# Re-scheduling of the MLA layer: rotary-key banks, split query projection, and the hand-over from the first head group to the second key/value phase

A Trainium2 kernel in raw Bass for eight cores, reviewed for correctness before it was run.

## The reference

~~~python
import jax, jax.numpy as jnp
from jax import lax
import numpy as np
D_MODEL = 1024
BATCH = 16
SEQ = 2048
DEPTH = 2
CHUNK = 64
Q_BLOCK = 128
N_MIXERS = 2
N_RET_LAYERS = (DEPTH + 1) // 2
N_MLA_LAYERS = DEPTH // 2
RMS_EPS = 1e-6
ROPE_THETA = 10000.0
RET_HEADS = D_MODEL // 256
RET_QK_DIM = 256
RET_V_DIM = 2 * D_MODEL // RET_HEADS
RET_GAMMA_BASE = -5.0
MLA_HEADS = D_MODEL // 128
MLA_Q_RANK = 384
MLA_KV_RANK = D_MODEL // 4
MLA_NOPE_DIM = 128
MLA_ROPE_DIM = 64
MLA_V_DIM = 128
MLA_QK_DIM = MLA_NOPE_DIM + MLA_ROPE_DIM
MASK_VALUE = -1e30
FFN_DIM = 2816
CONV_WIDTH = 3
kernel_name = "hybrid_retention_mla_convffn_trunk"
def rms_norm(x, gain):
    xf = x.astype(jnp.float32)
    y = xf * lax.rsqrt(jnp.mean(xf * xf, axis=-1, keepdims=True) + RMS_EPS)
    return (y * gain.astype(jnp.float32)).astype(x.dtype)
def rope(x, pos):
    half = x.shape[-1] // 2
    inv_freq = ROPE_THETA ** (-jnp.arange(half, dtype=jnp.float32) / half)
    ang = pos.astype(jnp.float32)[:, None] * inv_freq[None, :]
    cos = jnp.cos(ang)[None, :, None, :]
    sin = jnp.sin(ang)[None, :, None, :]
    xf = x.astype(jnp.float32)
    x1, x2 = xf[..., :half], xf[..., half:]
    return jnp.concatenate([x1 * cos - x2 * sin, x2 * cos + x1 * sin], axis=-1).astype(x.dtype)
def retention_mixer(h, w_in, gn_gain, w_out):
    B, S, _ = h.shape
    H, dk, dv = RET_HEADS, RET_QK_DIM, RET_V_DIM
    proj = h @ w_in
    q, k, v, g = jnp.split(proj, [H * dk, 2 * H * dk, 2 * H * dk + H * dv], axis=-1)
    pos = jnp.arange(S)
    q = rope(q.reshape(B, S, H, dk), pos)
    k = rope(k.reshape(B, S, H, dk), pos) * (dk ** -0.5)
    v = v.reshape(B, S, H, dv)
    n_chunks = S // CHUNK
    def to_chunks(t):
        return t.reshape(B, n_chunks, CHUNK, H, t.shape[-1]).transpose(1, 0, 3, 2, 4)
    log_gamma = jnp.log1p(-jnp.exp2(RET_GAMMA_BASE - jnp.arange(H, dtype=jnp.float32)))
    idx = jnp.arange(CHUNK, dtype=jnp.float32)
    intra_decay = jnp.exp(log_gamma[:, None, None] * jnp.abs(idx[:, None] - idx[None, :]))
    q_decay = jnp.exp(log_gamma[:, None] * (idx + 1.0))[:, :, None]
    k_decay = jnp.exp(log_gamma[:, None] * (CHUNK - 1.0 - idx))[:, :, None]
    chunk_decay = jnp.exp(log_gamma * CHUNK)[:, None, None]
    def step(state, qkv):
        qc, kc, vc = qkv
        scores = jnp.einsum('bhid,bhjd->bhij', qc, kc) * intra_decay
        inner = jnp.einsum('bhij,bhjv->bhiv', scores, vc)
        cross = jnp.einsum('bhid,bhdv->bhiv', qc * q_decay, state)
        state = state * chunk_decay + jnp.einsum('bhjd,bhjv->bhdv', kc * k_decay, vc)
        return state, inner + cross
    state0 = jnp.zeros((B, H, dk, dv), jnp.float32)
    _, out = lax.scan(step, state0, (to_chunks(q), to_chunks(k), to_chunks(v)))
    out = out.transpose(1, 0, 3, 2, 4).reshape(B, S, H, dv)
    out = rms_norm(out, gn_gain).astype(h.dtype)
    out = out.reshape(B, S, H * dv) * jax.nn.silu(g)
    return out @ w_out
def mla_mixer(h, w_in, q_norm_g, w_qb, kv_norm_g, w_kvb, q_head_g, k_head_g, w_out):
    B, S, _ = h.shape
    H = MLA_HEADS
    proj = h @ w_in
    c_q, c_kv, k_rope = jnp.split(proj, [MLA_Q_RANK, MLA_Q_RANK + MLA_KV_RANK], axis=-1)
    q = (rms_norm(c_q, q_norm_g) @ w_qb).reshape(B, S, H, MLA_QK_DIM)
    kv = (rms_norm(c_kv, kv_norm_g) @ w_kvb).reshape(B, S, H, MLA_NOPE_DIM + MLA_V_DIM)
    k_nope, v = kv[..., :MLA_NOPE_DIM], kv[..., MLA_NOPE_DIM:]
    k_rope = jnp.broadcast_to(k_rope[:, :, None, :], (B, S, H, MLA_ROPE_DIM))
    k = jnp.concatenate([k_nope, k_rope], axis=-1)
    q = rms_norm(q, q_head_g)
    k = rms_norm(k, k_head_g)
    pos = jnp.arange(S)
    q = jnp.concatenate([q[..., :MLA_NOPE_DIM], rope(q[..., MLA_NOPE_DIM:], pos)], axis=-1)
    k = jnp.concatenate([k[..., :MLA_NOPE_DIM], rope(k[..., MLA_NOPE_DIM:], pos)], axis=-1)
    q = q * (MLA_QK_DIM ** -0.5)
    chunk_id = jnp.arange(S) // CHUNK
    outs = []
    for blk in range(S // Q_BLOCK):
        start, stop = blk * Q_BLOCK, (blk + 1) * Q_BLOCK
        logits = jnp.einsum('bqhd,bkhd->bhqk', q[:, start:stop], k[:, :stop]).astype(jnp.float32)
        mask = chunk_id[None, :stop] <= chunk_id[start:stop, None]
        logits = jnp.where(mask, logits, MASK_VALUE)
        p = jax.nn.softmax(logits, axis=-1).astype(v.dtype)
        outs.append(jnp.einsum('bhqk,bkhd->bqhd', p, v[:, :stop]))
    o = jnp.concatenate(outs, axis=1).reshape(B, S, H * MLA_V_DIM)
    return o @ w_out
def conv_ffn(h, w_in, conv_w, conv_b, w_out):
    a, g = jnp.split(h @ w_in, 2, axis=-1)
    g = lax.conv_general_dilated(
        g, conv_w[:, None, :], window_strides=(1,), padding=[(CONV_WIDTH - 1, 0)],
        dimension_numbers=('NWC', 'WIO', 'NWC'), feature_group_count=FFN_DIM) + conv_b
    return (jax.nn.silu(g) * a) @ w_out
def setup_inputs(seed: int = 0) -> dict:
    key = jax.random.key(seed)
    ks = jax.random.split(key, 20)
    def dense(k, lead, fan_in, fan_out):
        return jax.random.normal(k, (lead, fan_in, fan_out), jnp.float32) * (fan_in ** -0.5)
    def gain(k, shape):
        return 1.0 + 0.01 * jax.random.normal(k, shape, jnp.float32)
    R, M, L = N_RET_LAYERS, N_MLA_LAYERS, DEPTH
    ret_in_width = 2 * RET_HEADS * RET_QK_DIM + 2 * RET_HEADS * RET_V_DIM
    mla_in_width = MLA_Q_RANK + MLA_KV_RANK + MLA_ROPE_DIM
    return {
        "x": jax.random.normal(ks[0], (BATCH, SEQ, D_MODEL), jnp.float32),
        "ret_norm": gain(ks[1], (R, D_MODEL)),
        "ret_w_in": dense(ks[2], R, D_MODEL, ret_in_width),
        "ret_gn": gain(ks[3], (R, RET_HEADS, RET_V_DIM)),
        "ret_w_out": dense(ks[4], R, RET_HEADS * RET_V_DIM, D_MODEL),
        "mla_norm": gain(ks[5], (M, D_MODEL)),
        "mla_w_in": dense(ks[6], M, D_MODEL, mla_in_width),
        "mla_q_norm": gain(ks[7], (M, MLA_Q_RANK)),
        "mla_w_qb": dense(ks[8], M, MLA_Q_RANK, MLA_HEADS * MLA_QK_DIM),
        "mla_kv_norm": gain(ks[9], (M, MLA_KV_RANK)),
        "mla_w_kvb": dense(ks[10], M, MLA_KV_RANK, MLA_HEADS * (MLA_NOPE_DIM + MLA_V_DIM)),
        "mla_q_head_norm": gain(ks[11], (M, MLA_QK_DIM)),
        "mla_k_head_norm": gain(ks[12], (M, MLA_QK_DIM)),
        "mla_w_out": dense(ks[13], M, MLA_HEADS * MLA_V_DIM, D_MODEL),
        "ffn_norm": gain(ks[14], (L, D_MODEL)),
        "ffn_w_in": dense(ks[15], L, D_MODEL, 2 * FFN_DIM),
        "ffn_conv_w": jax.random.normal(ks[16], (L, CONV_WIDTH, FFN_DIM), jnp.float32) * (CONV_WIDTH ** -0.5),
        "ffn_conv_b": 0.01 * jax.random.normal(ks[17], (L, FFN_DIM), jnp.float32),
        "ffn_w_out": dense(ks[18], L, FFN_DIM, D_MODEL),
    }
def reference(x, ret_norm, ret_w_in, ret_gn, ret_w_out, mla_norm, mla_w_in, mla_q_norm, mla_w_qb,
              mla_kv_norm, mla_w_kvb, mla_q_head_norm, mla_k_head_norm, mla_w_out,
              ffn_norm, ffn_w_in, ffn_conv_w, ffn_conv_b, ffn_w_out):
    for i in range(DEPTH):
        j = i // N_MIXERS
        if i % N_MIXERS == 0:
            x = x + retention_mixer(rms_norm(x, ret_norm[j]), ret_w_in[j], ret_gn[j], ret_w_out[j])
        else:
            x = x + mla_mixer(rms_norm(x, mla_norm[j]), mla_w_in[j], mla_q_norm[j], mla_w_qb[j],
                              mla_kv_norm[j], mla_w_kvb[j], mla_q_head_norm[j], mla_k_head_norm[j],
                              mla_w_out[j])
        x = x + conv_ffn(rms_norm(x, ffn_norm[i]), ffn_w_in[i], ffn_conv_w[i], ffn_conv_b[i], ffn_w_out[i])
    return x
~~~

## The kernel before

This version passed the check below.

Parts that the change does not touch are left out, as marked.

~~~python
import numpy as np
from contextlib import ExitStack
import concourse.bass as bass
import concourse.mybir as mybir
from concourse.bass_utils import run_bass_kernel_spmd
F32 = mybir.dt.float32
BF16 = mybir.dt.bfloat16
AF = mybir.ActivationFunctionType
ALU = mybir.AluOpType
D = 1024
S = 2048
NC8 = 8
EPS = 1e-6
THETA = 10000.0
FFN = 2816
NF = FFN // 128
RING = 8
SLOT = 2048
def _kt(w):
    K, C = w.shape
    return np.ascontiguousarray(w.reshape(K // 128, 128, C).transpose(1, 0, 2))
def _col(v):
# ... lines 23 to 99 left out
P_RETN, P_RETGN, P_MLAN, P_QN, P_KVN, P_QHN, P_QHR, P_KHN, P_KHR, P_FFNN, P_CW, P_CB = (
    0, 8, 24, 32, 35, 37, 38, 39, 40, 41, 57, 57 + 132)
P_KDEC = 57 + 132 + 44
NPRM = P_KDEC + 16
GAM = [1.0 - 2.0 ** (-5.0 - h) for h in range(4)]
# ... lines 105 to 163 left out
class KB:
    def __init__(self, nc, es):
# ... lines 166 to 168 left out
        for e in self.eng:
            self.semh[e] = es.enter_context(nc.semaphore('sem_' + e))
# ... lines 171 to 217 left out
    def dma(self, e, chan, out, in_, reads=(), writes=(), after=(), **kw):
        if chan not in self.dcnt:
            self.dcnt[chan] = 0
            self.semh[chan] = self.es.enter_context(self.nc.semaphore('d_' + chan))
# ... lines 222 to 262 left out
def build_program(nseq=2, layers=('ret', 'ffn0', 'mla', 'ffn1')):
    nc = bass.Bass("TRN2", target_bir_lowering=False)
    widx, wtot = weight_index()
    xin = nc.dram_tensor("xin", [nseq, 4, 4, 128, 2, 512], F32, kind="ExternalInput").ap()
    wts = nc.dram_tensor("wts", [wtot], F32, kind="ExternalInput").ap()
    prm_d = nc.dram_tensor("prm", [128, NPRM], F32, kind="ExternalInput").ap()
    rrope_d = nc.dram_tensor("rrope", [4, 128, 2, 512], F32, kind="ExternalInput").ap()
    mrope_d = nc.dram_tensor("mrope", [128, 2, S], F32, kind="ExternalInput").ap()
    ptab_d = nc.dram_tensor("ptab", [4, 128, 512], F32, kind="ExternalInput").ap()
    etab_d = nc.dram_tensor("etab", [4, 128, 512], F32, kind="ExternalInput").ap()
    misc_d = nc.dram_tensor("misc", [128, 768], F32, kind="ExternalInput").ap()
    xout = nc.dram_tensor("xout", [nseq, 4, 4, 128, 2, 512], F32, kind="ExternalOutput").ap()
    with ExitStack() as es:
        kb = KB(nc, es)
        def sb(name, shape, dt):
            return es.enter_context(nc.sbuf_tensor(name, shape, dt))
# ... lines 279 to 293 left out
        psum = es.enter_context(nc.psum_tensor("psum", [128, 8, 512], F32))
# ... lines 295 to 340 left out
        def COPY(out, in_, reads, writes):
            return kb.op('dve', lambda e: e.tensor_copy(out=out, in_=in_), reads, writes)
        def bank(i):
            return psum[:, i, :], pb[i]
        def rms_rstd(ps_ap, ps_buf, nfeat, out, outb):
# ... lines 346 to 351 left out
        class Norm:
            def __init__(self, gcol):
                self.gcol = gcol; self.hb = [[None] * 8 for _ in range(4)]; self.sqs = {}
            def sq(self, ti, half, off, eng='act'):
# ... lines 356 to 364 left out
                self.sqs[ti, half] = (v, b)
            def sums(self, ti, bi):
                ps, psb = bank(bi)
                for c in range(8):
# ... lines 369 to 476 left out
        def ret_layer(N, nxt, first):
# ... lines 478 to 488 left out
            AB = ar.tensor("r_ab", [128, 2, 4, 512], F32, 89)
# ... lines 490 to 492 left out
            P = ar.tensor("r_P", [128, 4, 512], BF16, 93)
# ... lines 494 to 497 left out
            W = {}
# ... lines 499 to 507 left out
            def rotate(h, it, nm, dst, dstb, ab):
# ... lines 509 to 515 left out
                A = AB[:, k, 0:2, :]; B = AB[:, k, 2:4, :]
# ... lines 517 to 520 left out
            def vblocks(h, it, rot):
                for tb in range(it * 4, it * 4 + 4):
# ... lines 523 to 528 left out
                    ACT(vt[:, tb, :], pv, AF.Copy, [pvb], [vb[tb]])
            def turn(h, it, ktokb):
                for pair in range(2):
                    bi = rotp(); pt_, ptb_ = bank(bi)
# ... lines 533 to 541 left out
            def state(h, it, ktokb, sstb, stbb):
                g512 = float(GAM[h] ** 512)
                for c in range(2):
                    bi = rotp(); ps, psb = bank(bi)
                    for b in range(4):
                        MM(ps, ktok[:, it % 2, b, c * 128:(c + 1) * 128], vt[:, it * 4 + b, :], b == 0, b == 3,
# ... lines 548 to 551 left out
                    elif it == 1:
                        STT(sst[:, c, :], sst[:, c, :], g512, ps, ALU.mult, ALU.add, [sstb, psb], [sstb])
                        ACT(stb[:, 1, c, :], sst[:, c, :], AF.Copy, [sstb], [stbb[1]])
                    else:
                        STT(stb[:, 2, c, :], sst[:, c, :], g512, ps, ALU.mult, ALU.add, [sstb, psb], [stbb[2]])
            def gates(h, it, groups, banks):
                for gc in groups:
                    w, wbf = W[h, 'ga' if gc < 2 else 'gb']
                    pg, pgb = bank(banks[gc])
                    for c in range(8):
                        MM(pg, w[:, c, (gc % 2) * 128:(gc % 2 + 1) * 128], hT[:, it, c, :], c == 0, c == 7,
                           [wbf, hb[it][c]], [pgb], signal=(c == 7))
                    evs.append(lambda pg=pg, pgb=pgb, gc=gc: ACT(sg[:, gc, :], pg, AF.Silu, [pgb], [sgb[gc]]))
            evs = []
            def flush_gates():
# ... lines 567 to 571 left out
            if first:
# ... lines 573 to 576 left out
                load(0, ['oa', 'ob'], after=xb[2][6:7])
                nsq(0); N.sums(0, 6); N.scale(0)
            else:
                load(0, ['q', 'k', 'va', 'vb', 'ga', 'gb', 'oa', 'ob'])
            for h in range(4):
# ... lines 582 to 585 left out
                if h:
                    load_rt(0); load_rt(1)
                    for it in range(4):
                        q(it); ypop(1); k_(it); ypop(1)
                        if it < 2:
                            load_rt(it + 2)
                else:
                    if first:
                        nsq(1)
                    q(0)
                    if first:
                        N.sums(1, 7); N.scale(1)
                    k_(0); load_rt(2)
                    q(1); k_(1); load_rt(3)
                    vblocks(0, 0, rotv); vblocks(0, 1, rotv)
                    nsq(2)
                    if not first:
                        gates(0, 0, [0, 1], gb0)
                    N.sums(2, 0)
                    nsq(3)
                    flush_gates()
                    N.scale(2)
                    q(2)
                    N.sums(3, 4); N.scale(3)
                    k_(2); vblocks(0, 2, rotv)
                    q(3); k_(3); vblocks(0, 3, rotv)
# ... lines 612 to 620 left out
                sstb = ar.buf('r_sst', 97, 4)
                tn = lambda it: turn(h, it, ktokb)
                stt = lambda it: state(h, it, ktokb, sstb, stbb)
                if h == 0:
# ... lines 625 to 632 left out
                    tn(2); stt(1); stt(2)
                else:
                    vblocks(h, 0, rotp); tn(0); vblocks(h, 1, rotp); stt(0); tn(1)
                    vblocks(h, 2, rotp); stt(1); tn(2); vblocks(h, 3, rotp); stt(2)
                if h < 3:
                    load(h + 1, ['va', 'vb'])
                else:
                    wpre(['f0i%d' % i for i in range(4)])
                sqnb = [ar.buf('r_sqn%d' % i, 89 + i, 1) for i in range(4)]
                Pb = [ar.buf('r_P%d' % i, 93 + i, 1) for i in range(4)]
                tgb = [ar.buf('r_tg%d' % i, 97 + 2 * i, 2) for i in range(4)]
                for it in range(4):
                    g = h * 4 + it
                    def scores(r):
                        N_ = 512 - 128 * r
                        ps, psb = bank(4 + r % 2)
                        for c in range(2):
                            MM(ps[:, 0:N_], kT[:, it, c, r * 128:(r + 1) * 128], qT[:, it, c, 128 * r:512], c == 0, c == 1,
# ... lines 651 to 653 left out
                    def values(r):
                        c0 = 128 * r
                        for vc in range(4):
                            MM(psum[:, vc, c0:512], vt[:, it * 4 + r, vc * 128:(vc + 1) * 128], P[:, r, 0:512 - c0],
                               it == 0 and r == 0, r == 3, [vb[it * 4 + r], Pb[r]], [pb[vc]], signal=(vc == 3))
                    scores(0); scores(1)
                    if h == 3 and it == 3 and nxt is not None:
                        nxt.scale(0, range(4, 8))
                    if h == 3 and it >= 2 and nxt is not None:
                        nxt.sq(it - 2, 0, 32); nxt.sq(it - 2, 1, 36)
                    if it > 0:
                        for vc in range(4):
                            for c in range(2):
                                MM(psum[:, vc, :], stb[:, it - 1, c, vc * 128:(vc + 1) * 128], qT[:, it, c, :], c == 0, False,
                                   [stbb[it - 1], qb[it]], [pb[vc]], signal=(c == 1))
                    values(0); scores(2); values(1); scores(3)
                    ypop(2)
                    if h == 3 and it >= 2 and nxt is not None:
                        nxt.sums(it - 2, roty())
                    values(2); values(3)
                    nx = tiles[g + 1] if g + 1 < 16 else None
                    gbk = {0: 4, 1: 5, 2: 1, 3: 2}
                    for vc in range(4):
                        ACT(sqn[:, vc, :], psum[:, vc, :], AF.Square, [pb[vc]], [sqnb[vc]])
                        gcol = P_RETGN + h * 4 + vc
                        STT(tg[:, vc, :], psum[:, vc, :], prm[:, gcol:gcol + 1], sg[:, vc, :], ALU.mult, ALU.mult,
                            [pb[vc], prmb, sgb[vc]], [tgb[vc]])
                    if nx:
                        gates(nx[0], nx[1], [0, 1], gbk)
                    ypop(2)
                    pss, pssb = bank(0)
                    MM(pss, ones[:], et[:], True, False, [etb, onesb], [pssb], signal=False)
                    for vc in range(4):
                        MM(pss, ones[:], sqn[:, vc, :], False, vc == 3, [sqnb[vc], onesb], [pssb], signal=(vc == 3))
                    ACT(rstd[:], pss, AF.Ln, [pssb], [rstdb], scale=1.0 / 512)
                    ACT(rstd[:], rstd[:], AF.Exp, [rstdb], [rstdb], scale=-0.5)
                    if h == 3 and it == 3 and nxt is not None:
                        ypop(2)
                        nxt.scale(1, range(0, 4))
# ... lines 693 to 701 left out
                    if it == 2:
                        if h < 3:
                            load(h + 1, ['ga', 'gb'])
                        else:
                            wpre(['f0i4', 'f0i5'])
                            if nxt is not None:
                                nxt.scale(0, range(0, 4))
                    def ychunk(rot, d, h, it):
                        w, wbf = W[h, 'oa' if d < 4 else 'ob']
                        py, pyb = bank(rot())
                        for vc in range(4):
                            MM(py, w[:, vc, (d % 4) * 128:(d % 4 + 1) * 128], u[:, vc, :], vc == 0, vc == 3,
                               [wbf, ub], [pyb], signal=(vc == 3))
                        x_add(d, it, py, pyb, True)
                    pendx[it] += 8
                    for d in range(8):
                        todo.append(lambda rot, d=d, h=h, it=it, f=ychunk: f(rot, d, h, it))
            return todo
        def mla_layer(N, nxt):
# ... lines 721 to 725 left out
            cqnA = ar.tensor("m_cqn", [128, 2, 3, 512], BF16, 40); cqnB = ar.tensor("m_cqn", [128, 2, 3, 512], BF16, 8)
            cq = lambda tt: cqnA[:, tt] if tt < 2 else cqnB[:, tt - 2]
            cqb = [ar.buf('m_cq0', 40, 3), ar.buf('m_cq1', 43, 3), None, None]
            ckvn = ar.tensor("m_ckvn", [128, 4, 2, 512], BF16, 0); ckb = [None] * 4
            xg = ar.tensor("m_xg", [128, 512], BF16, 14)
# ... lines 731 to 742 left out
            onT = ar.tensor("m_on", [128, 4, 4, 512], BF16, 80.5); onb = [[None] * 4 for _ in range(4)]
            sqq = ar.tensor("m_sqq", [128, 3, 512], BF16, 96.5)
            P = ar.tensor("m_P", [128, 3, 512], BF16, 99.5)
            sqk = ar.tensor("m_sqk", [128, 5, 512], BF16, 99.5)
            otok = ar.tensor("m_ot", [128, 2, 4, 128], BF16, 102.5)
            rsq = ar.tensor("m_rsq", [128, 2, 512], F32, 36)
            def load_rope(it):
                kb.dma('sp', 'mrope', mrope[:], mrope_d[:, :, it * 512:(it + 1) * 512], writes=[mropeb])
            for a in range(2):
                z = KrT[64:128, 0, :] if a == 0 else KrT[0:64, 1, :]
                kb.op('dve', lambda e, z=z: e.memset(z, 0.0), writes=krb[a])
            TT(gqk[:], prm[:, P_QHN:P_QHN + 1], prm[:, P_KHN:P_KHN + 1], ALU.mult, [prmb], [gqkb])
            wi = [wload('mi%d' % i, slot(i)) for i in range(3)]
            wq = [wload('mq0', slot(7))]
            wkn, wknb = wload('mkn', slot(3)); wv, wvb = wload('mv', slot(4))
            load_rope(0)
            def proj(tt, fcs):
                for fc in fcs:
                    w, wbf = wi[fc // 2]; col = (fc % 2) * 128
                    for c in range(8):
                        MM(psum[:, fc, :], w[:, c, col:col + 128], hT[:, tt, c, :], c == 0, c == 7,
                           [wbf, hb[tt][c]], [pb[fc]], signal=(c == 7))
            def q_norm(tt):
                pss, pssb = bank(6)
                for k in range(3):
                    MM(pss, ones[:], sq3[:, k, :], k == 0, k == 2, [sq3b, onesb], [pssb], signal=(k == 2))
                rms_rstd(pss, pssb, 384, rstd, rstdb)
                if tt >= 2:
                    cqb[tt] = ar.buf('m_cq%d' % tt, 8 + 3 * (tt - 2), 3)
                for k in range(3):
                    STT(cq(tt)[:, k, :], psum[:, k, :], prm[:, P_QN + k:P_QN + k + 1], rstd[:], ALU.mult, ALU.mult,
                        [pb[k], prmb, rstdb], [cqb[tt]])
            def kv_norm(tt):
                pss, pssb = bank(7)
                for k in range(2):
                    MM(pss, ones[:], sq3[:, 3 + k, :], k == 0, k == 1, [sq3c, onesb], [pssb], signal=(k == 1))
                rms_rstd(pss, pssb, 256, rstd2, rstd2b)
                ckb[tt] = ar.buf('m_ck%d' % tt, 2 * tt, 2)
                for k in range(2):
                    STT(ckvn[:, tt, k, :], psum[:, 3 + k, :], prm[:, P_KVN + k:P_KVN + k + 1], rstd2[:], ALU.mult, ALU.mult,
                        [pb[3 + k], prmb, rstd2b], [ckb[tt]])
            def k_rope(tt):
                ts = slice(tt * 512, (tt + 1) * 512)
                pr, prb = bank(7)
                for b in range(4):
                    MM(pr[:, b:b + 1], sqkr[:, b * 128:(b + 1) * 128], blocks[:, 0:1], True, True, [sqkrb, onesb], [prb],
                       signal=(b == 3))
                COPY(ssr[:, tt * 4:tt * 4 + 4], pr[:, 0:4], [prb], [ssrb])
                pr, prb = bank(6)
                MM(pr, rotb[:], xg[:], True, True, [constb, xgb[0]], [prb])
                TT(t12[:, 0, :], xg[:], mrope[:, 0, :], ALU.mult, [xgb[0], mropeb], [tb_[0]])
                TT(t12[:, 1, :], pr, mrope[:, 1, :], ALU.mult, [prb, mropeb], [tb_[1]])
                if tt < 3:
                    load_rope(tt + 1)
                TT(KrT[0:64, 0, ts], t12[0:64, 0, :], t12[0:64, 1, :], ALU.add, tb_, [krb[0][tt]])
                TT(KrT[64:128, 1, ts], t12[64:128, 0, :], t12[64:128, 1, :], ALU.add, tb_, [krb[1][tt]])
            xgb = [None]
            xg1 = ar.tensor("m_xg", [128, 512], BF16, 68); xg0 = xg; xg = xg1; xgb[0] = ar.buf('m_xg', 68, 1)
            for tt in range(4):
                if tt == 0:
                    N.sq(2, 0, 80.5); N.sq(2, 1, 84.5)
                proj(tt, range(0, 3))
                ACT(sq3[:, 0:3, :], psum[:, 0:3, :], AF.Square, [pb[0], pb[1], pb[2]], [sq3b])
                proj(tt, [3])
                if tt > 0:
                    k_rope(tt - 1)
                q_norm(tt)
                if tt < 2:
                    N.sums(2 + tt, 6)
                proj(tt, [4, 5])
                if tt < 2:
                    N.scale(2 + tt)
                ACT(sq3[:, 3:5, :], psum[:, 3:5, :], AF.Square, [pb[3], pb[4]], [sq3c])
                ACT(sqkr[:], psum[:, 5, :], AF.Square, [pb[5]], [sqkrb])
                ACT(xg[:], psum[:, 5, :], AF.Identity, [pb[5], prmb], [xgb[0]], scale=prm[:, P_KHR:P_KHR + 1])
                if tt == 0:
                    N.sq(3, 0, 80.5); N.sq(3, 1, 84.5)
                kv_norm(tt)
            k_rope(3)
            xg = xg0; xgb[0] = ar.buf('m_xg', 14, 1)
            vb = [ar.buf('m_v%d' % i, 55 + i * 65 / 64, 65 / 64) for i in range(16)]
            qnb = [[ar.buf('m_qn%d_%d' % (i, a), 71.5 + 2 * i + a, 1) for a in range(2)] for i in range(3)]
            qrb = [ar.buf('m_qr%d' % i, 77.5 + i, 1) for i in range(3)]
            onb = [[ar.buf('m_on%d_%d' % (a, i), 80.5 + 4 * i + a, 1) for i in range(4)] for a in range(4)]
            sqqb = [ar.buf('m_sqq%d' % a, 96.5 + a, 1) for a in range(2)]; sqrb = ar.buf('m_sqr', 98.5, 1)
            rsqa = [ar.buf('m_rsq%d' % a, 36 + 2 * a, 2) for a in range(2)]
            rsqh = [[Buf('m_rsqh%d%d' % (a, r)) for r in range(2)] for a in range(2)]
            for a in range(2):
                for r in range(2):
                    kb.handoff(rsqh[a][r], [rsqa[a]])
            kb.op('dve', lambda e: e.memset(Vt[:, :, :, 128:129], 1.0), writes=vb)
            roty = Rot([5, 6, 7]); wq.extend([wload('mq%d' % (i + 1), slot(i)) for i in range(3)])
            rot3 = Rot([2, 3, 4]); held = []
            def rots():
                b = rot3()
                while b in held:
                    b = rot3()
                return b
            order = [(0, 3), (0, 0), (0, 2), (0, 1), (1, 0), (1, 1), (1, 2), (1, 3)]
            units = [(G, p, it) for G in range(2) for p, it in order]
            steps = [(n, hh, jb) for n in range(16) for hh in range(2) for jb in range(4 * units[n][2] + 4)]
            stages = []; todo = []; fins = []; later = []
            made = [0]; clock = [0]
            def qchain(n):
                G, p, it = units[n]
                s = n % 3
                def project():
                    load_rope(it)
                    w, wbf = wq[G * 2 + p]
                    for j in range(3):
                        for c in range(3):
                            MM(psum[:, 5 + j, :], w[:, c, j * 128:(j + 1) * 128], cq(it)[:, c, :], c == 0, c == 2,
                               [wbf, cqb[it]], [pb[5 + j]], signal=(c == 2))
                    later.append(lambda: ACT(sqq[:, 2, :], psum[:, 7, :], AF.Square, [pb[7]], [sqrb]))
                def square(a):
                    later.append(lambda: ACT(sqq[:, a, :], psum[:, 5 + a, :], AF.Square, [pb[5 + a]], [sqqb[a]]))
                def sums():
                    bi = rots(); held.insert(0, bi)
                    ps, psb = bank(bi)
                    for a in range(2):
                        MM(ps, halves[:, a, :], sqq[:, a, :], a == 0, False, [sqqb[a], onesb], [psb], signal=False)
                    MM(ps, blocks[:], sqq[:, 2, :], False, True, [sqrb, onesb], [psb])
                    def log():
                        held.remove(bi)
                        ACT(rstd[:], ps, AF.Ln, [psb], [rstdb], bias=EPS, scale=1.0 / 192)
                    later.append(log)
                def root():
                    def fn():
                        ACT(rstd[:], rstd[:], AF.Exp, [rstdb], [rstdb], scale=-0.5)
                        for a in range(2):
                            for r in range(2):
                                kb.dma('sp', 'rs%d%d' % (a, r), rsq[64 * r:64 * r + 64, a, :], rstd[64 * a:64 * a + 64, :],
                                       reads=[rstdb], writes=[rsqh[a][r]])
                    later.append(fn)
                def scale_r():
                    STT(xg0[:], psum[:, 7, :], prm[:, P_QHR:P_QHR + 1], rstd[:], ALU.mult, ALU.mult,
                        [pb[7], prmb, rstdb], [xgb[0]])
                def scale_n(a):
                    STT(Qn[:, s, a, :], psum[:, 5 + a, :], gqk[:], rsq[:, a, :], ALU.mult, ALU.mult,
                        [pb[5 + a], gqkb] + rsqh[a], [qnb[s][a]])
                def turn():
                    MM(psum[:, 7, :], rotb[:], xg0[:], True, True, [constb, xgb[0]], [pb[7]])
                def rope():
                    PTT(rsq[:, 0, :], xg0[:], mrope[:, 0, :], ALU.mult, [xgb[0], mropeb], rsqh[0])
                    TT(rsq[:, 1, :], psum[:, 7, :], mrope[:, 1, :], ALU.mult, [pb[7], mropeb], rsqh[1])
                    PTT(Qr[:, s, :], rsq[:, 0, :], rsq[:, 1, :], ALU.add, rsqh[0] + rsqh[1], [qrb[s]])
                    made[0] = n + 1
                    if n == 15:
                        for a in range(2):
                            for r in range(2):
                                kb.handoff(rsqa[a], [rsqh[a][r]])
                        ring_i[0] += 7
                        wpre(['f1i%d' % i for i in range(6)])
                none = lambda: None
                stages.extend([project, lambda: square(0), lambda: square(1), sums, root, none, scale_r, turn, none,
                               lambda: scale_n(0), lambda: scale_n(1), rope])
            def run_later():
                fs = later[:]
                later.clear()
                for f in fs:
                    f()
            def tick():
                clock[0] += 1
                if fins and fins[0][0] <= clock[0]:
                    fins.pop(0)[1](None)
                elif stages:
                    stages.pop(0)()
                elif todo:
                    todo.pop(0)(roty)
            def need(n):
                while made[0] <= n:
                    stages.pop(0)()
                    run_later()
            def out_chunk(rot, it, d):
                py, pyb = bank(rot())
                for hl in range(4):
                    MM(py, wos[0][:, hl, d * 128:(d + 1) * 128], onT[:, it, hl, :], hl == 0, hl == 3,
                       wos[1] + [onb[hl][it]], [pyb], signal=(hl == 3))
                x_add(d, it, py, pyb, True)
            def kv(G):
                pssk, psskb = bank(1)
                sqkb = [ar.buf('m_sqk%d' % i, 99.5 + i, 1) for i in range(5)]
                begun = []
                rot4 = Rot([2, 3, 4, 0])
                def rotp():
                    b = rot4()
                    while b in held:
                        b = rot4()
                    return b
                prev = []
                for i in range(16):
                    for _ in range(2):
                        if todo:
                            todo.pop(0)(roty)
                    if i >= 1 and not begun and not todo:
                        qchain(8 * G)
                        begun.append(1)
                    if begun:
                        tick()
                    hl, tt = i // 4, i % 4
                    h = 4 * G + hl
                    ts = slice(tt * 512, (tt + 1) * 512)
                    pk, pkb = bank(rotp())
                    for c in range(2):
                        MM(pk, wkn[:, c, h * 128:(h + 1) * 128], ckvn[:, tt, c, :], c == 0, c == 1, [wknb, ckb[tt]], [pkb],
                           signal=(c == 1))
                    if G == 0:
                        knb[hl][tt] = ar.buf('m_kn%d_%d' % (hl, tt), 16 + 4 * hl + tt, 1)
                    COPY(KnT[:, hl, ts], pk, [pkb], [knb[hl][tt]])
                    run_later()
                    pv, pvb = bank(rotp())
                    for c in range(2):
                        MM(pv, ckvn[:, i // 4, c, (i % 4) * 128:(i % 4 + 1) * 128], wv[:, c, G * 512:(G + 1) * 512], c == 0, c == 1,
                           [wvb, ckb[i // 4]], [pvb], signal=(c == 1))
                    pv4 = pv.rearrange("p (a b) -> p a b", a=4)
                    ACT(Vt[:, i, :, 0:128], pv4, AF.Copy, [pvb], [vb[i]])
                    k = i % 5
                    if i % 2 == 0 and i < 13:
                        PTT(sqk[:, k, :], KnT[:, hl, ts], KnT[:, hl, ts], ALU.mult, [knb[hl][tt]], [sqkb[k]])
                    else:
                        ACT(sqk[:, k, :], KnT[:, hl, ts], AF.Square, [knb[hl][tt]], [sqkb[k]])
                    def tiny(hl=hl, tt=tt, k=k):
                        for b in range(4):
                            col = (tt * 4 + b) * 4 + hl
                            MM(pssk[:, col:col + 1], sqk[:, k, b * 128:(b + 1) * 128], ones[:, 0:1], True, True,
                               [sqkb[k], onesb], [psskb], signal=(b == 3))
                    prev.append(tiny)
                    if i > 2:
                        prev.pop(0)()
                while prev:
                    prev.pop(0)()
                TT(rstdk[:], pssk[:, 0:64].rearrange("p (a b) -> p a b", b=4),
                   ssr[:].unsqueeze(2).to_broadcast([128, 16, 4]), ALU.add, [psskb, ssrb], [rstdkb])
# ... lines 976 to 981 left out
            def emit_S(n, hh, jb):
# ... lines 983 to 985 left out
                c0 = max(jb * 128 - i0, 0); N_ = 512 - c0
                bi = rots(); held.append(bi)
                ps, psb = bank(bi)
                diag = jb >= 4 * it
                MM(ps[:, 0:N_], KnT[:, hl, jb * 128:(jb + 1) * 128], Qn[:, s, hh, c0:512], True, False,
                   [knb[hl][jb // 4], qnb[s][hh]], [psb], signal=False)
                MM(ps[:, 0:N_], KrT[:, hh, jb * 128:(jb + 1) * 128], Qr[:, s, c0:512], False, not diag,
                   [krb[hh][jb // 4], qrb[s]], [psb], signal=not diag)
                if diag:
                    MM(ps[:, 0:128], identb[:], negmb[:], False, True, [constb], [psb])
                return bi
            pcnt = 0; fcnt = 0
            def fin(rot, q, hl, it):
                bi = rots() if rot is None else rot()
                pt, ptb = bank(bi)
                for b in range(4):
                    MM(pt[:, b * 128:(b + 1) * 128], otok[:, q, b, :], identb[:], True, True, [otb[q], constb], [ptb],
                       signal=(b == 3))
                COPY(onT[:, it, hl, :], pt, [ptb], [onb[hl][it]])
            def push(G, it):
                pendx[it] += 8
                todo.extend([lambda rot, d=d: out_chunk(rot, it, d) for d in range(8)])
                if G == 1 and nxt is not None and it < 3:
                    if it == 0:
                        todo.append(lambda rot: (nxt.sq(it, 0, 32, 'pool'), nxt.sq(it, 1, 36, 'pool')))
                    if it:
                        todo.append(lambda rot: nxt.sums(it - 1, rot()))
                        for c in range(0, 8, 2):
                            todo.append(lambda rot, c=c: nxt.scale(it - 1, [c, c + 1]))
                        if it == 1:
                            todo.append(lambda rot: (nxt.sq(1, 0, 32, 'pool'), nxt.sq(1, 1, 36, 'pool')))
            def values(n, hh, jb, k):
                nonlocal fcnt
# ... lines 1019 to 1021 left out
                for b in range(c0 // 128, 4):
                    kb.op('pe', lambda e: e.matmul(
                        psum[:, b // 3, (b % 3) * 129:(b % 3) * 129 + 129],
                        P[:, k, b * 128 - c0:b * 128 - c0 + 128], Vt[:, jb, hl, 0:129],
                        start=(jb == 0 and b % 3 == 0), stop=(jb == 4 * it + b), skip_group_check=True),
                        [vb[jb], Pb[k]], [pb[b // 3]], signal=(b >= 2))
                if jb >= 4 * it + 2:
                    a = jb - 4 * it - 2; bs = slice(3 * a, 3 + a); nb = 3 - 2 * a
                    o4 = psum[:, a, 0:129 * nb].rearrange("p (b c) -> p b c", c=129)
                    kb.op('dve', lambda e: e.reciprocal(out=rden[:, q, bs], in_=o4[:, :, 128]), [pb[a]], [rdenb[q]])
                    TT(otok[:, q, bs, :], o4[:, :, 0:128], rden[:, q, bs].unsqueeze(2).to_broadcast([128, nb, 128]), ALU.mult,
                       [pb[a], rdenb[q]], [otb[q]])
                if jb == 4 * it + 3:
                    fcnt += 1
                    fins.append((clock[0] + 3, lambda rot: fin(rot, q, hl, it)))
                    if p == 1 and hh == 1:
                        fins.append((clock[0] + 3, lambda rot: push(G, it)))
            for G in range(2):
                kv(G)
                while todo:
                    todo.pop(0)(roty)
                Pb = [ar.buf('m_P%d' % i, 99.5 + i, 1) for i in range(3)]
                otb = [ar.buf('m_ot%d' % i, 102.5 + i, 1) for i in range(2)]
                wos = wload('mo%d' % G, slot(5), 2)
                mine = [x for x in steps if units[x[0]][0] == G]
                pend = [emit_S(*mine[0]), emit_S(*mine[1])]
                last = None
                for si, (n, hh, jb) in enumerate(mine):
                    _, p, it = units[n]
                    if hh == 0 and jb == 0:
                        if n == 8 * G:
                            qchain(n + 1)
                        if n + 2 < 8 * G + 8:
                            qchain(n + 2)
                    bi = pend.pop(0); held.remove(bi)
                    ps, psb = bank(bi)
                    c0 = max(jb * 128 - it * 512, 0); N_ = 512 - c0
                    k = pcnt % 3; pcnt += 1
                    hl = 2 * p + hh
                    ACT(P[:, k, 0:N_], ps[:, 0:N_], AF.Exp, [psb, rstdkb], [Pb[k]], scale=rstdk[:, jb, hl:hl + 1])
                    run_later()
                    if si + 2 < len(mine):
                        pend.append(emit_S(*mine[si + 2]))
                    tick()
                    if last is not None:
                        values(*last)
                    last = (n, hh, jb, k)
                values(*last)
                if G == 0:
                    while fins:
                        fins.pop(0)[1](None)
            rem = []
            for _, f in fins:
                rem.append(f)
            out = todo + rem[:-1]
            todo = []
            rem[-1](None)
            return out + todo
        miscf = ar.tensor("miscf", [128, 512], F32, 100); miscb = ar.buf('misc', 100, 2)
        kb.dma('sp', 'misc', miscf[:], misc_d[:, 0:512], writes=[miscb])
        for j in range(4):
            x_load(0, 0, j)
        if layers[0] == 'ret':
            rt_begin()
        for j in range(4):
            x_load(0, 1, j)
        for dst, c0 in ((identb, 256), (negmb, 384), (rotb, 128)):
            COPY(dst[:], miscf[:, c0:c0 + 128], [miscb], [constb])
        for tt in (2, 3):
            for j in range(4):
                x_load(0, tt, j)
        gain = {'ret': P_RETN, 'ffn0': P_FFNN, 'mla': P_MLAN, 'ffn1': P_FFNN + 8}
        flow = [(s, li, ly) for s in range(nseq) for li, ly in enumerate(layers)]
        norm = Norm(gain[flow[0][2]]); todo = []
        for i, (s, li, ly) in enumerate(flow):
            nxt = Norm(gain[flow[i + 1][2]]) if i + 1 < len(flow) else None
            if ly != 'ret' and norm.hb[0][0] is None:
                for ti in (0, 1):
                    norm.sq(ti, 0, 32); norm.sq(ti, 1, 36); norm.sums(ti, ti); norm.scale(ti)
            if ly == 'ret':
                todo = ret_layer(norm, nxt, i == 0)
            elif ly == 'mla':
                todo = mla_layer(norm, nxt)
            else:
                ffn_layer(int(ly[3]), norm, todo, nxt, s, li == len(layers) - 1)
                todo = []
            norm = nxt
        while todo:
            todo.pop(0)(Rot([6, 7]))
        if layers[-1][:3] != 'ffn':
            for tt in range(4):
# ... lines 1113 to 1116 left out
_PROG = {}
def _get_prog(nseq, layers):
    key = (nseq, tuple(layers))
    if key not in _PROG:
        _PROG[key] = build_program(nseq, layers)
    return _PROG[key]
def kernel(**inp):
    inp = {k: np.asarray(v) for k, v in inp.items()}
    x = inp['x'].astype(np.float32, copy=False)
    B = x.shape[0]
# ... lines 1127 to 1133 left out
    for c in range(NC8):
        in_maps.append({"xin": xl[c * nseq:(c + 1) * nseq], "wts": wts, "prm": prm, "rrope": rrope,
                        "mrope": mrope, "ptab": ptab, "etab": etab, "misc": misc})
    res = run_bass_kernel_spmd(nc, in_maps, core_ids=list(range(NC8)))
# ... lines 1138 to 1141 left out
~~~

## The change

The change fills tensor-engine bubbles in the MLA layer. In the latent projections the rotary-key work of the previous tile moves between the last two projection columns, with its PSUM banks passed in. The query projection is cut into three stages, each of which queues its own square. The last head transpose of head group 0 and the `push` that queues its last eight output chunks move into the key/value phase of group 1, and the chunks now run on that phase's own banks, so the query chain can start there at once on banks 5 to 7.

~~~diff
--- before.py
+++ after.py
@@ -780,16 +780,16 @@
                 ckb[tt] = ar.buf('m_ck%d' % tt, 2 * tt, 2)
                 for k in range(2):
                     STT(ckvn[:, tt, k, :], psum[:, 3 + k, :], prm[:, P_KVN + k:P_KVN + k + 1], rstd2[:], ALU.mult, ALU.mult,
                         [pb[3 + k], prmb, rstd2b], [ckb[tt]])
-            def k_rope(tt):
+            def k_rope(tt, b0, b1):
                 ts = slice(tt * 512, (tt + 1) * 512)
-                pr, prb = bank(7)
+                pr, prb = bank(b0)
                 for b in range(4):
                     MM(pr[:, b:b + 1], sqkr[:, b * 128:(b + 1) * 128], blocks[:, 0:1], True, True, [sqkrb, onesb], [prb],
                        signal=(b == 3))
                 COPY(ssr[:, tt * 4:tt * 4 + 4], pr[:, 0:4], [prb], [ssrb])
-                pr, prb = bank(6)
+                pr, prb = bank(b1)
                 MM(pr, rotb[:], xg[:], True, True, [constb, xgb[0]], [prb])
                 TT(t12[:, 0, :], xg[:], mrope[:, 0, :], ALU.mult, [xgb[0], mropeb], [tb_[0]])
                 TT(t12[:, 1, :], pr, mrope[:, 1, :], ALU.mult, [prb, mropeb], [tb_[1]])
                 if tt < 3:
@@ -803,23 +803,24 @@
                     N.sq(2, 0, 80.5); N.sq(2, 1, 84.5)
                 proj(tt, range(0, 3))
                 ACT(sq3[:, 0:3, :], psum[:, 0:3, :], AF.Square, [pb[0], pb[1], pb[2]], [sq3b])
                 proj(tt, [3])
-                if tt > 0:
-                    k_rope(tt - 1)
                 q_norm(tt)
                 if tt < 2:
-                    N.sums(2 + tt, 6)
-                proj(tt, [4, 5])
+                    N.sums(2 + tt, 7)
+                proj(tt, [4])
+                if tt > 0:
+                    k_rope(tt - 1, 7, 6)
+                proj(tt, [5])
                 if tt < 2:
                     N.scale(2 + tt)
                 ACT(sq3[:, 3:5, :], psum[:, 3:5, :], AF.Square, [pb[3], pb[4]], [sq3c])
                 ACT(sqkr[:], psum[:, 5, :], AF.Square, [pb[5]], [sqkrb])
                 ACT(xg[:], psum[:, 5, :], AF.Identity, [pb[5], prmb], [xgb[0]], scale=prm[:, P_KHR:P_KHR + 1])
                 if tt == 0:
                     N.sq(3, 0, 80.5); N.sq(3, 1, 84.5)
                 kv_norm(tt)
-            k_rope(3)
+            k_rope(3, 6, 0)
             xg = xg0; xgb[0] = ar.buf('m_xg', 14, 1)
             vb = [ar.buf('m_v%d' % i, 55 + i * 65 / 64, 65 / 64) for i in range(16)]
             qnb = [[ar.buf('m_qn%d_%d' % (i, a), 71.5 + 2 * i + a, 1) for a in range(2)] for i in range(3)]
             qrb = [ar.buf('m_qr%d' % i, 77.5 + i, 1) for i in range(3)]
@@ -845,18 +846,17 @@
             made = [0]; clock = [0]
             def qchain(n):
                 G, p, it = units[n]
                 s = n % 3
-                def project():
-                    load_rope(it)
+                def project(j):
+                    if j == 2:
+                        load_rope(it)
                     w, wbf = wq[G * 2 + p]
-                    for j in range(3):
-                        for c in range(3):
-                            MM(psum[:, 5 + j, :], w[:, c, j * 128:(j + 1) * 128], cq(it)[:, c, :], c == 0, c == 2,
-                               [wbf, cqb[it]], [pb[5 + j]], signal=(c == 2))
-                    later.append(lambda: ACT(sqq[:, 2, :], psum[:, 7, :], AF.Square, [pb[7]], [sqrb]))
-                def square(a):
-                    later.append(lambda: ACT(sqq[:, a, :], psum[:, 5 + a, :], AF.Square, [pb[5 + a]], [sqqb[a]]))
+                    for c in range(3):
+                        MM(psum[:, 5 + j, :], w[:, c, j * 128:(j + 1) * 128], cq(it)[:, c, :], c == 0, c == 2,
+                           [wbf, cqb[it]], [pb[5 + j]], signal=(c == 2))
+                    sb_ = sqqb[j] if j < 2 else sqrb
+                    later.append(lambda: ACT(sqq[:, j, :], psum[:, 5 + j, :], AF.Square, [pb[5 + j]], [sb_]))
                 def sums():
                     bi = rots(); held.insert(0, bi)
                     ps, psb = bank(bi)
                     for a in range(2):
@@ -893,9 +893,9 @@
                                 kb.handoff(rsqa[a], [rsqh[a][r]])
                         ring_i[0] += 7
                         wpre(['f1i%d' % i for i in range(6)])
                 none = lambda: None
-                stages.extend([project, lambda: square(0), lambda: square(1), sums, root, none, scale_r, turn, none,
+                stages.extend([lambda: project(2), lambda: project(0), lambda: project(1), none, sums, root, none, scale_r, turn, none,
                                lambda: scale_n(0), lambda: scale_n(1), rope])
             def run_later():
                 fs = later[:]
                 later.clear()
@@ -920,9 +920,9 @@
                        wos[1] + [onb[hl][it]], [pyb], signal=(hl == 3))
                 x_add(d, it, py, pyb, True)
             def kv(G):
                 pssk, psskb = bank(1)
-                sqkb = [ar.buf('m_sqk%d' % i, 99.5 + i, 1) for i in range(5)]
+                sqkb = [ar.buf('m_sqk%d' % i, 99.5 + i, 1) for i in range(3)]
                 begun = []
                 rot4 = Rot([2, 3, 4, 0])
                 def rotp():
                     b = rot4()
@@ -930,16 +930,22 @@
                         b = rot4()
                     return b
                 prev = []
                 for i in range(16):
-                    for _ in range(2):
+                    if i in (1, 2):
+                        while fins and (i == 2 or len(fins) > 1):
+                            fins.pop(0)[1](rotp)
+                    if i == 3:
+                        sqkb.extend(ar.buf('m_sqk%d' % j, 99.5 + j, 1) for j in (3, 4))
+                    for _ in range(2 if i > 3 else 0):
                         if todo:
-                            todo.pop(0)(roty)
-                    if i >= 1 and not begun and not todo:
+                            todo.pop(0)(rotp)
+                    if i >= 1 and not begun:
                         qchain(8 * G)
                         begun.append(1)
                     if begun:
-                        tick()
+                        if stages:
+                            stages.pop(0)()
                     hl, tt = i // 4, i % 4
                     h = 4 * G + hl
                     ts = slice(tt * 512, (tt + 1) * 512)
                     pk, pkb = bank(rotp())
@@ -1066,11 +1072,8 @@
                     if last is not None:
                         values(*last)
                     last = (n, hh, jb, k)
                 values(*last)
-                if G == 0:
-                    while fins:
-                        fins.pop(0)[1](None)
             rem = []
             for _, f in fins:
                 rem.append(f)
             out = todo + rem[:-1]
~~~

## The check

The check is the build for the chip, then a run in the instruction-level simulator with its race detector on. The run must end, and the outputs must be finite and agree with the reference within bounds. The ways it can end:

A. it passes
B. a data race: two accesses to the same memory (SBUF, PSUM or DRAM) that nothing orders, a PSUM bank conflict among them
C. a semaphore race: a wait that different increments can meet, or an increment or clear that is not ordered with a wait and can change what the wait sees
D. deadlock or hang: instructions wait on each other for ever, whether the build finds the cycle, the simulator stops, or the run times out
E. NaN or inf turns up in an output or on the way
F. wrong values: finite, but they differ from the reference by more than the check allows
G. a read of memory that was never written or still holds another tile's data, or an access out of bounds
H. the build refuses the kernel: no space, an operand or instruction that the hardware rules do not allow, or a check of the builder such as low-precision accumulation
I. the chip stops the program with an error

## The review, before the run

The kernel orders its engines through `reads`/`writes` lists on `kb.op` and through `ar.buf` hand-overs. The test is therefore whether every value is still consumed, in emission order, before its storage is renamed or rewritten. The bodies of `kb.op` and `ar.buf` are not shown and the change leaves them alone.

**Arena 99.5 to 104.5 (least trust).** `sqk` slots 3 and 4 overlie `otok` at 102.5 and 103.5. The last `fin` of group 0 is now emitted inside `kv(1)`, so renaming all five slots at entry would be wrong.
- `values(*last)` is followed by no tick, so two entries remain: `fin` for unit 7, `hh` 1, and `push`. The `hh` 0 entry was due 16 steps earlier.
- At i=1, `len(fins) > 1` pops `fin`. At i=2 `push` runs. At i=3 `sqkb.extend(...)` takes slots 3 and 4, after the transposes that read `otb[q]`.
- `k = i % 5` first reaches 3 at i=3, after the extend. Slots 0 to 2 overlie only `P`, whose last reader is already emitted.
- `otb` is rebound only after `kv(1)`, so the late `fin` names the old buffers.

**Output weights.** `out_chunk` reads `wos` late, when called. The eight chunks pop two per trip at i=4 to 7, before `wos = wload('mo%d' % G, ...)`. All four `onb[hl][3]` are written by then. If the deferred `push` saw G=1, its extra branch would still be skipped because `it` is 3.

**Banks inside `kv`.**
- Chunks and `fin` now take `rotp`, banks 2, 3, 4 and 0; the old `roty` would have hit the query chain's banks 5 to 7. Bank 1 stays with `pssk`.
- Each `rotp` result is consumed in the same breath. The one result kept longer, in `sums`, is in `held`, which `rotp` skips. At most one bank is held there, so the search ends.

**Stage count.** There are now 13 stages, one per trip from i=1 to i=13, so `rope` lands before 16 and `made[0]` is set. The final `while todo` on `roty` finds nothing left in either group. Dropping `tick()` stops `clock` during `kv`, which only delays a comparison.

**Split projection.**
- `project(2)` overwrites bank 7 after the previous unit's `rope` read it. Banks 5 and 6 follow `scale_n`. All carry `pb`.
- The square of j=1 runs in the next `run_later`; `none` and then `sums` come after it. `need` also calls `run_later` after each stage.
- `j` and `sb_` are locals of each call, so the lambdas do not share them.
- `load_rope(it)` is still in the unit's first stage, after the last unit's `rope`.
- Pool squares for the next layer at 36 overlap `rsq`, but `tick` takes `todo` only when `stages` is empty, after unit 15's hand-off.

**Rotary key.**
- `k_rope(tt - 1, 7, 6)` still precedes the writes of `sqkr` and `xg` for `tt`, and `mrope` still holds tile tt-1.
- Bank 7 goes through `N.sums(2 + tt, 7)`, `k_rope`, then `kv_norm`; bank 6 through `q_norm`, then `k_rope`. Each group closes before the next opens.
- This needs `N.sums` to evacuate its bank itself. The body is hidden, but the retention layer rotates banks between `nxt.sums` and `nxt.scale`, which supports it.
- `k_rope(3, 6, 0)` uses bank 0 after `q_norm(3)` read it.
- `rstd` and `rstd2` keep their order of writers and readers.

**Semaphores and deadlock.** No signal is added or dropped; each unsignalled run ends in a signalled matmul in the same helper. Waits refer only to earlier emitted work, so no cycle forms. `mrope` and the `rs` channels keep one transfer between consumers.

**PSUM flags and numerics.** The Trainium skill's PSUM page says a `first_mm` clears written bits over the whole bank. No new pair of open groups shares a bank. The arithmetic is unchanged.

Chances: A 89, B 3, C 1, D 1.5, E 0.5, F 2.5, G 1.5, H 0.5, I 0.5.

Forecast: A.

## The result

The version passed the check. It also gave the right result on a Trainium2 chip.

## Why

The result shows that the final text holds. No run with a part left out is shown, so each slip below is not run.

**Late transpose against `sqk`.** `sqk` starts at 99.5 and `otok` at 102.5, so `sqk` slots 3 and 4 lie on the two `otok` slots.
- After group 0, `values(*last)` leaves two entries in `fins`: the last `fin` and `push`.
- In `kv(1)` the condition `while fins and (i == 2 or len(fins) > 1):` emits `fin` at i=1 and `push` at i=2.
- `if i == 3:` then takes slots 3 and 4, and `k = i % 5` first reaches 3 in that same trip.
- The transposes that read `otok` are therefore in the program before the new buffers are named.
- Slots 0 to 2 lie on `P`, whose readers all precede `kv(1)`.
- Had `range(5)` stayed at entry, the slots would have changed owner before their last reader was emitted. What that breaks depends on `ar.buf`, whose body is left out.

**Output chunks beside the query chain.** `push` queues eight chunks at i=2, and they are emitted two per trip at i=4 to 7.
- The 13 stages run at i=1 to 13: `project(2)`, `project(0)` and `project(1)` at 1 to 3, `scale_r` at 8, `turn` at 9, `scale_n` at 11 and 12, `rope` at 13.
- Banks 5 to 7 thus hold live query projections through i=4 to 7.
- `todo.pop(0)(rotp)` puts the chunks on 2, 3, 4 or 0 and skips `held`.
- The old `roty` argument would have overwritten bank 7 before `scale_r` read it. The buffer lists would have ordered that overwrite, so the likely outcome is wrong values and not a race.
- The old condition `not todo` had kept chunks and chain apart. Removing it needs chunks that stay off banks 5 to 7 while the chain is live, which the new bank rotation gives.

**Weights of the chunks.** `out_chunk` looks up `wos` when it is called. All eight calls come before `wos = wload('mo%d' % G, slot(5), 2)` for group 1. Chunks left over past that line would have used the other group's weights.

**Split projection.** Each `project(j)` writes one bank and queues its own square; `j` and `sb_` belong to that call.
- In `kv`, `run_later()` follows the stage in the same trip. In the step loop it precedes the next `tick()`. In `need` it follows every stage.
- All three squares are thus emitted before `sums` reads `sqq`.
- `load_rope(it)` stays in the unit's first stage, and `stages` is first in, first out, so the previous unit's `rope` has already read `mrope`.

**Rotary key.** `k_rope(tt - 1, 7, 6)` stands before `proj(tt, [5])`. The writes of `sqkr` and `xg` for the new tile come later, so the old tile's values are still there. `load_rope(tt + 1)` comes after `k_rope` has read `mrope`. Placing the call after the ACT lines would have given one tile the next tile's key.

**Bank 7 after `N.sums`.** At tt=1 `N.sums(3, 7)` is followed by `k_rope(0, 7, 6)` and only then by `N.scale(3)`. This works if `sums` reads its bank out before it returns. Most of its body is left out; the pass and the chip result agree with that reading.

**Not settled.** The bodies of `kb.op` and `ar.buf` and parts of `Norm`, `emit_S` and `values` are left out, so what those parts do is inferred from use. Whether the new order is faster is not shown.

## On a chip

The Trainium skill's page "PSUM — Partial Sum Buffer" says data and written bits persist across kernels on a core. Here the chip gave the right result too; the groups visible in the changed code open with a start flag or follow one in the same helper.

## The review in hindsight

The forecast of A was right. The deciding step was counting the trips of `kv(1)`: `fin` at i=1, `push` at i=2, slots 3 and 4 taken at i=3, and `k` first reaching 3 at i=3. The second was seeing that the chunks now run beside live banks 5 to 7, with the sentence "the old `roty` would have hit the query chain's banks 5 to 7".

One sentence is loose. "The `hh` 0 entry was due 16 steps earlier" mixes queueing with being due. That entry is queued in the step of unit 7 with `hh` 1 and `jb` 0, and is due three ticks later, at `jb` 3. The conclusion that two entries remain is unaffected.

The review also marked its reliance on `N.sums` evacuating its own bank as an inference from other code, which was the proper standing for it.

## What to carry to other kernels

When work is deferred past a phase boundary, list everything it reads when it is finally emitted: its storage, its bank and any variable looked up at call time. Then count the trip in which each of these is renamed or rebound. When a guard that kept two activities apart is removed, check that neither takes a bank in which the other still holds a live value, because reuse of a live bank that the buffer lists order can give wrong values with no race to report it.
